# Moving the low-part weight split of six projection items from the Vector engine to GpSimd during the forgetting-attention phase

A Trainium2 kernel in raw Bass, reviewed for correctness before it was run.

## The reference

~~~python
import jax, jax.numpy as jnp
from jax import lax
import numpy as np
D_MODEL = 1024
BATCH = 1
SEQ = 1024
DEPTH = 1
D_MIX = D_MODEL
N_MIXERS = 4
GROUP_WIDTH = D_MIX // N_MIXERS
HEAD_DIM = 64
EPS = 1e-6
MASK_VALUE = -1e30
FOX_HEADS = GROUP_WIDTH // HEAD_DIM
FOX_BLOCK = 128
SSD_HEADS = GROUP_WIDTH // HEAD_DIM
SSD_GROUPS = 2
SSD_STATE = 64
SSD_CONV = 4
SSD_CHUNK = 128
SSD_CONV_DIM = GROUP_WIDTH + 2 * SSD_GROUPS * SSD_STATE
GLA_HEADS = 4
GLA_KEY_DIM = GROUP_WIDTH // 2
GLA_HEAD_K = GLA_KEY_DIM // GLA_HEADS
GLA_HEAD_V = GROUP_WIDTH // GLA_HEADS
GLA_GATE_RANK = 16
GLA_TAU = 16.0
GLA_CHUNK = 64
HGRN_HEADS = 4
HGRN_EXPAND = 64
HGRN_FDIM = HGRN_HEADS * HGRN_EXPAND
HGRN_HEAD_V = GROUP_WIDTH // HGRN_HEADS
HGRN_CHUNK = 16
N_MEM = 256
XA_HEADS = 4
XA_HEAD_DIM = D_MODEL // XA_HEADS
D_FF = 256 * ((8 * D_MODEL // 3 + 255) // 256)
FFN_CONV = 3
IN_SPLITS = (
    GROUP_WIDTH, GROUP_WIDTH, GROUP_WIDTH, FOX_HEADS,
    GROUP_WIDTH, SSD_CONV_DIM, SSD_HEADS,
    GLA_KEY_DIM, GLA_KEY_DIM, GROUP_WIDTH, GLA_GATE_RANK, GROUP_WIDTH,
    HGRN_FDIM, HGRN_FDIM, GROUP_WIDTH, GROUP_WIDTH,
)
D_IN = sum(IN_SPLITS)
kernel_name = 'hybrid_fox_ssd_gla_hgrn2_block'
def rms_norm(x, w):
    xf = x.astype(jnp.float32)
    y = xf * lax.rsqrt(jnp.mean(xf * xf, axis=-1, keepdims=True) + EPS)
    return (y * w.astype(jnp.float32)).astype(x.dtype)
def split_columns(t, sizes):
    cuts = np.cumsum(np.asarray(sizes))[:-1].tolist()
    return jnp.split(t, cuts, axis=-1)
def causal_depthwise_conv(x, w, bias):
    k_width, c = w.shape
    y = lax.conv_general_dilated(
        x, w[:, None, :].astype(x.dtype), window_strides=(1,), padding=((k_width - 1, 0),),
        dimension_numbers=('NWC', 'WIO', 'NWC'), feature_group_count=c)
    return y + bias.astype(y.dtype)
def scan_chunk_states(d_state, decay):
    def step(s, inp):
        ds, g = inp
        return s * g + ds, s
    s0 = jnp.zeros_like(d_state[:, 0])
    _, s_in = lax.scan(step, s0, (jnp.moveaxis(d_state, 1, 0), jnp.moveaxis(decay, 1, 0)))
    return jnp.moveaxis(s_in, 0, 1)
def chunked_gated_linear_attention(q, k, v, log_decay, chunk):
    b, t, h, dk = q.shape
    dv = v.shape[-1]
    n = t // chunk
    f32 = jnp.float32
    q = q.astype(f32).reshape(b, n, chunk, h, dk)
    k = k.astype(f32).reshape(b, n, chunk, h, dk)
    v = v.astype(f32).reshape(b, n, chunk, h, dv)
    g_cs = jnp.cumsum(log_decay.astype(f32).reshape(b, n, chunk, h, dk), axis=2)
    q_dec = q * jnp.exp(g_cs)
    k_inv = k * jnp.exp(-g_cs)
    k_end = k * jnp.exp(g_cs[:, :, -1:] - g_cs)
    causal = jnp.tril(jnp.ones((chunk, chunk), bool))
    att = jnp.where(causal, jnp.einsum('bnihd,bnjhd->bnhij', q_dec, k_inv), 0.0)
    o = jnp.einsum('bnhij,bnjhv->bnihv', att, v)
    d_state = jnp.einsum('bnjhd,bnjhv->bnhdv', k_end, v)
    s_in = scan_chunk_states(d_state, jnp.exp(g_cs[:, :, -1])[..., None])
    o = o + jnp.einsum('bnihd,bnhdv->bnihv', q_dec, s_in)
    return o.reshape(b, t, h, dv)
def forgetting_attention(q, k, v, f_logit, q_norm, k_norm, o_norm):
    b, t, _ = q.shape
    q = rms_norm(q.reshape(b, t, FOX_HEADS, HEAD_DIM), q_norm)
    k = rms_norm(k.reshape(b, t, FOX_HEADS, HEAD_DIM), k_norm)
    v = v.reshape(b, t, FOX_HEADS, HEAD_DIM)
    cum_log_f = jnp.cumsum(jax.nn.log_sigmoid(f_logit.astype(jnp.float32)), axis=1)
    cum_log_f = jnp.transpose(cum_log_f, (0, 2, 1))
    scale = HEAD_DIM ** -0.5
    pos = jnp.arange(t)
    outs = []
    for start in range(0, t, FOX_BLOCK):
        end = start + FOX_BLOCK
        logits = jnp.einsum('bqhd,bkhd->bhqk', q[:, start:end], k[:, :end]).astype(jnp.float32) * scale
        logits = logits + cum_log_f[:, :, start:end, None] - cum_log_f[:, :, None, :end]
        causal = pos[start:end, None] >= pos[None, :end]
        probs = jax.nn.softmax(jnp.where(causal, logits, MASK_VALUE), axis=-1)
        outs.append(jnp.einsum('bhqk,bkhd->bqhd', probs.astype(v.dtype), v[:, :end]))
    o = rms_norm(jnp.concatenate(outs, axis=1), o_norm)
    return o.reshape(b, t, GROUP_WIDTH)
def ssd_chunked_scan(x, dt, a, bm, cm):
    b, t, h, p = x.shape
    n = t // SSD_CHUNK
    rep = h // bm.shape[2]
    cs = (b, n, SSD_CHUNK)
    bh = jnp.repeat(bm.astype(jnp.float32), rep, axis=2).reshape(*cs, h, SSD_STATE)
    ch = jnp.repeat(cm.astype(jnp.float32), rep, axis=2).reshape(*cs, h, SSD_STATE)
    xdt = (x * dt[..., None]).reshape(*cs, h, p)
    a_cs = jnp.cumsum((dt * a).reshape(*cs, h), axis=2)
    causal = jnp.tril(jnp.ones((SSD_CHUNK, SSD_CHUNK), bool))[:, :, None]
    seg = a_cs[:, :, :, None, :] - a_cs[:, :, None, :, :]
    decay = jnp.where(causal, jnp.exp(jnp.where(causal, seg, 0.0)), 0.0)
    scores = jnp.einsum('bnihs,bnjhs->bnijh', ch, bh) * decay
    y = jnp.einsum('bnijh,bnjhp->bnihp', scores, xdt)
    to_end = jnp.exp(a_cs[:, :, -1:, :] - a_cs)
    d_state = jnp.einsum('bnjhs,bnjhp->bnhps', bh * to_end[..., None], xdt)
    s_in = scan_chunk_states(d_state, jnp.exp(a_cs[:, :, -1, :])[..., None, None])
    y = y + jnp.einsum('bnihs,bnhps->bnihp', ch * jnp.exp(a_cs)[..., None], s_in)
    return y.reshape(b, t, h, p)
def mamba2_mixer(z, xbc, dt_raw, conv_w, conv_b, dt_bias, a_log, d_skip, g_norm):
    b, t, _ = z.shape
    f32 = jnp.float32
    xbc = jax.nn.silu(causal_depthwise_conv(xbc, conv_w, conv_b))
    xs, bm, cm = split_columns(xbc, (GROUP_WIDTH, SSD_GROUPS * SSD_STATE, SSD_GROUPS * SSD_STATE))
    xs = xs.reshape(b, t, SSD_HEADS, HEAD_DIM).astype(f32)
    dt = jax.nn.softplus(dt_raw.astype(f32) + dt_bias.astype(f32))
    a = -jnp.exp(a_log.astype(f32))
    y = ssd_chunked_scan(xs, dt, a, bm.reshape(b, t, SSD_GROUPS, SSD_STATE),
                         cm.reshape(b, t, SSD_GROUPS, SSD_STATE))
    y = y + xs * d_skip.astype(f32)[:, None]
    y = y.reshape(b, t, GROUP_WIDTH) * jax.nn.silu(z.astype(f32))
    y = rms_norm(y.reshape(b, t, SSD_GROUPS, GROUP_WIDTH // SSD_GROUPS),
                 g_norm.reshape(SSD_GROUPS, GROUP_WIDTH // SSD_GROUPS))
    return y.reshape(b, t, GROUP_WIDTH).astype(z.dtype)
def gla_mixer(q, k, v, gate_lr, r, w_gate_up, b_gate, o_norm):
    b, t, _ = q.shape
    log_alpha = jax.nn.log_sigmoid((gate_lr @ w_gate_up + b_gate).astype(jnp.float32)) / GLA_TAU
    shp = (b, t, GLA_HEADS, GLA_HEAD_K)
    o = chunked_gated_linear_attention(q.reshape(shp) * GLA_HEAD_K ** -0.5, k.reshape(shp),
                                       v.reshape(b, t, GLA_HEADS, GLA_HEAD_V), log_alpha.reshape(shp), GLA_CHUNK)
    o = rms_norm(o, o_norm).reshape(b, t, GROUP_WIDTH)
    return (o * jax.nn.silu(r.astype(jnp.float32))).astype(q.dtype)
def hgrn2_mixer(q, f_logit, inp, g, lower_bound, o_norm):
    b, t, _ = q.shape
    z = f_logit.astype(jnp.float32)
    lb = lower_bound.astype(jnp.float32)
    log_f = jnp.log(lb + (1.0 - lb) * jax.nn.sigmoid(z))
    one_minus_f = (1.0 - lb) * jax.nn.sigmoid(-z)
    shp = (b, t, HGRN_HEADS, HGRN_EXPAND)
    o = chunked_gated_linear_attention(q.reshape(shp), one_minus_f.reshape(shp),
                                       inp.reshape(b, t, HGRN_HEADS, HGRN_HEAD_V), log_f.reshape(shp), HGRN_CHUNK)
    o = rms_norm(o, o_norm).reshape(b, t, GROUP_WIDTH)
    return (o * jax.nn.silu(g.astype(jnp.float32))).astype(q.dtype)
def memory_cross_attention(h, mem_n, w_q, w_kv, w_o, q_norm, k_norm):
    b, t, _ = h.shape
    m = mem_n.shape[1]
    q = rms_norm((h @ w_q).reshape(b, t, XA_HEADS, XA_HEAD_DIM), q_norm)
    k, v = jnp.split(mem_n @ w_kv, 2, axis=-1)
    k = rms_norm(k.reshape(b, m, XA_HEADS, XA_HEAD_DIM), k_norm)
    v = v.reshape(b, m, XA_HEADS, XA_HEAD_DIM)
    logits = jnp.einsum('bthd,bmhd->bhtm', q, k).astype(jnp.float32) * XA_HEAD_DIM ** -0.5
    probs = jax.nn.softmax(logits, axis=-1).astype(v.dtype)
    o = jnp.einsum('bhtm,bmhd->bthd', probs, v).reshape(b, t, D_MODEL)
    return o @ w_o
def conv_glu_ffn(h, w_up, conv_w, conv_b, w_down):
    gate, val = jnp.split(h @ w_up, 2, axis=-1)
    gate = causal_depthwise_conv(gate, conv_w, conv_b)
    return (jax.nn.silu(gate) * val) @ w_down
def setup_inputs(seed: int = 0) -> dict:
    key = jax.random.key(seed)
    ks = iter(jax.random.split(key, 48))
    f32 = jnp.float32
    L = DEPTH
    def nrm(shape, scale):
        return jax.random.normal(next(ks), shape, f32) * scale
    def gain(shape):
        return 1.0 + nrm(shape, 0.02)
    def unif(shape, lo, hi):
        return jax.random.uniform(next(ks), shape, f32, lo, hi)
    x = nrm((BATCH, SEQ, D_MODEL), 1.0)
    mem = nrm((BATCH, N_MEM, D_MODEL), 1.0)
    ln_mix = gain((L, D_MODEL))
    w_in = nrm((L, D_MODEL, D_IN), D_MODEL ** -0.5)
    w_out = nrm((L, D_MIX, D_MODEL), D_MIX ** -0.5)
    fox_f_bias = unif((L, FOX_HEADS), 1.0, 4.0)
    fox_qn = gain((L, HEAD_DIM))
    fox_kn = gain((L, HEAD_DIM))
    fox_on = gain((L, HEAD_DIM))
    ssd_conv_w = nrm((L, SSD_CONV, SSD_CONV_DIM), SSD_CONV ** -0.5)
    ssd_conv_b = nrm((L, SSD_CONV_DIM), 0.02)
    dt0 = jnp.exp(unif((L, SSD_HEADS), float(np.log(1e-3)), float(np.log(1e-1))))
    ssd_dt_bias = dt0 + jnp.log(-jnp.expm1(-dt0))
    ssd_a_log = jnp.log(unif((L, SSD_HEADS), 1.0, 16.0))
    ssd_d = gain((L, SSD_HEADS))
    ssd_norm = gain((L, GROUP_WIDTH))
    gla_w_g2 = nrm((L, GLA_GATE_RANK, GLA_KEY_DIM), GLA_GATE_RANK ** -0.5)
    gla_b_g2 = nrm((L, GLA_KEY_DIM), 0.02)
    gla_norm = gain((L, GLA_HEAD_V))
    hgrn_lb_logits = nrm((L, HGRN_FDIM), 0.5)
    hgrn_norm = gain((L, HGRN_HEAD_V))
    ln_xattn = gain((L, D_MODEL))
    mem_norm = gain((D_MODEL,))
    xa_wq = nrm((L, D_MODEL, D_MODEL), D_MODEL ** -0.5)
    xa_wkv = nrm((L, D_MODEL, 2 * D_MODEL), D_MODEL ** -0.5)
    xa_wo = nrm((L, D_MODEL, D_MODEL), D_MODEL ** -0.5)
    xa_qn = gain((L, XA_HEAD_DIM))
    xa_kn = gain((L, XA_HEAD_DIM))
    ln_ffn = gain((L, D_MODEL))
    ffn_w_up = nrm((L, D_MODEL, 2 * D_FF), D_MODEL ** -0.5)
    ffn_conv_w = nrm((L, FFN_CONV, D_FF), FFN_CONV ** -0.5)
    ffn_conv_b = nrm((L, D_FF), 0.02)
    ffn_w_down = nrm((L, D_FF, D_MODEL), D_FF ** -0.5)
    return {
        'x': x, 'mem': mem, 'ln_mix': ln_mix, 'w_in': w_in, 'w_out': w_out,
        'fox_f_bias': fox_f_bias, 'fox_qn': fox_qn, 'fox_kn': fox_kn, 'fox_on': fox_on,
        'ssd_conv_w': ssd_conv_w, 'ssd_conv_b': ssd_conv_b, 'ssd_dt_bias': ssd_dt_bias,
        'ssd_a_log': ssd_a_log, 'ssd_d': ssd_d, 'ssd_norm': ssd_norm,
        'gla_w_g2': gla_w_g2, 'gla_b_g2': gla_b_g2, 'gla_norm': gla_norm,
        'hgrn_lb_logits': hgrn_lb_logits, 'hgrn_norm': hgrn_norm,
        'ln_xattn': ln_xattn, 'mem_norm': mem_norm, 'xa_wq': xa_wq, 'xa_wkv': xa_wkv,
        'xa_wo': xa_wo, 'xa_qn': xa_qn, 'xa_kn': xa_kn,
        'ln_ffn': ln_ffn, 'ffn_w_up': ffn_w_up, 'ffn_conv_w': ffn_conv_w,
        'ffn_conv_b': ffn_conv_b, 'ffn_w_down': ffn_w_down,
    }
def reference(x, mem, ln_mix, w_in, w_out, fox_f_bias, fox_qn, fox_kn, fox_on,
              ssd_conv_w, ssd_conv_b, ssd_dt_bias, ssd_a_log, ssd_d, ssd_norm,
              gla_w_g2, gla_b_g2, gla_norm, hgrn_lb_logits, hgrn_norm,
              ln_xattn, mem_norm, xa_wq, xa_wkv, xa_wo, xa_qn, xa_kn,
              ln_ffn, ffn_w_up, ffn_conv_w, ffn_conv_b, ffn_w_down):
    mem_n = rms_norm(mem, mem_norm)
    s = jax.nn.softmax(hgrn_lb_logits.astype(jnp.float32), axis=0)
    lower_bounds = jnp.concatenate([jnp.zeros_like(s[:1]), jnp.cumsum(s[1:], axis=0)], axis=0)
    lower_bounds = jnp.clip(lower_bounds, 0.0, 1.0 - 1e-6)
    for l in range(DEPTH):
        h = rms_norm(x, ln_mix[l])
        (fq, fk, fv, ff, sz, sxbc, sdt, gq, gk, gv, ga, gr, hq, hf, hi, hg) = split_columns(h @ w_in[l], IN_SPLITS)
        y_fox = forgetting_attention(fq, fk, fv, ff + fox_f_bias[l], fox_qn[l], fox_kn[l], fox_on[l])
        y_ssd = mamba2_mixer(sz, sxbc, sdt, ssd_conv_w[l], ssd_conv_b[l], ssd_dt_bias[l],
                             ssd_a_log[l], ssd_d[l], ssd_norm[l])
        y_gla = gla_mixer(gq, gk, gv, ga, gr, gla_w_g2[l], gla_b_g2[l], gla_norm[l])
        y_hgrn = hgrn2_mixer(hq, hf, hi, hg, lower_bounds[l], hgrn_norm[l])
        mixed = jnp.concatenate([y_fox.astype(x.dtype), y_ssd.astype(x.dtype),
                                 y_gla.astype(x.dtype), y_hgrn.astype(x.dtype)], axis=-1)
        x = x + mixed @ w_out[l]
        x = x + memory_cross_attention(rms_norm(x, ln_xattn[l]), mem_n, xa_wq[l], xa_wkv[l],
                                       xa_wo[l], xa_qn[l], xa_kn[l])
        x = x + conv_glu_ffn(rms_norm(x, ln_ffn[l]), ffn_w_up[l], ffn_conv_w[l], ffn_conv_b[l], ffn_w_down[l])
    return x
_drawn_inputs = setup_inputs
def setup_inputs(seed=0):
    import zlib
    import numpy as np
    out = dict(_drawn_inputs(seed))
    spreads = {}
    factors = {'fox_qn': 6.85,
     'fox_kn': 7.451,
     'fox_on': 7.083,
     'ssd_conv_b': 5.288,
     'ssd_d': 8.0,
     'ssd_norm': 6.986,
     'gla_b_g2': 8.0,
     'gla_norm': 8.0,
     'hgrn_norm': 8.0,
     'ln_xattn': 8.0,
     'mem_norm': 8.0,
     'xa_qn': 8.0,
     'xa_kn': 8.0,
     'ln_ffn': 5.084,
     'ffn_conv_b': 6.63}
    for name, (base, spread) in spreads.items():
        noise = np.random.default_rng([zlib.crc32(name.encode()), seed]).standard_normal(out[name].shape)
        drawn = base * np.exp(spread * noise) if base else spread * noise
        out[name] = __import__('jax').numpy.asarray(drawn.astype(out[name].dtype))
    for name, factor in factors.items():
        out[name] = (out[name] * factor).astype(out[name].dtype)
    return out
~~~

## The kernel before

This version passed the check below.

Parts that the change does not touch are left out, as marked.

~~~python
from contextlib import ExitStack
import concourse.bass as bass
from concourse import mybir
F32 = mybir.dt.float32
F32R = mybir.dt.float32r
ACT = mybir.ActivationFunctionType
ALU = mybir.AluOpType
AX = mybir.AxisListType
P = 128
D = 1024
T = 1024
KT = D // P
NT = T // P
NW = 512
EPS = 1e-6
LN_EXP = "natural_log_exp_and_others"
N_MEM = 256
XA_HEADS = 4
XA_DIM = D // XA_HEADS
D_FF = 2816
NF = D_FF // P
class Phase:
# ... lines 23 to 29 left out
    def sem(self, s):
        one = self.sem_stack.enter_context(self.nc.semaphore(f"{self.name}_{s}"))
        self.sems.append(one)
        return one
    def early_sem(self, s):
        one = self.early_stack.enter_context(self.nc.semaphore(f"{self.name}_{s}"))
# ... lines 36 to 40 left out
    def sb(self, s, shape, dtype=F32):
        return self.stack.enter_context(self.nc.sbuf_tensor(f"{self.name}_{s}", shape, dtype))
    def ps(self, s, shape):
        return self.stack.enter_context(self.nc.psum_tensor(f"{self.name}_{s}", shape, F32))
# ... lines 45 to 69 left out
NEG = -1e30
N_PAR = 7 + 4 + 10 + 4
OFF_FOX, OFF_FF = 0, 768
OFF_SZ, OFF_SX, OFF_DT = 772, 1028, 1540
OFF_GQ, OFF_GV, OFF_GA, OFF_GR = 1544, 1800, 2056, 2072
OFF_HQ = 2328
HALF_SEQ = [(0, 0), (1, 0), (0, 1), (1, 1)]
# ... lines 77 to 80 left out
FOX_ITEMS = [OFF_FOX + P * j for j in range(6)]
SSD_ITEMS = [OFF_SZ + P * j for j in range(2)] + [OFF_SX + P * j for j in range(4)]
GLA_ITEMS = [OFF_GQ + P * j for j in range(4)] + [OFF_GR + P * j for j in range(2)]
HGRN_ITEMS = [OFF_HQ + P * j for j in range(8)]
COLS = [None] + HGRN_ITEMS + FOX_ITEMS + SSD_ITEMS + GLA_ITEMS
N_ITEMS = len(COLS)
H0, F0, S0, G0 = 1, 9, 15, 21
PAD = 4
SW = PAD + T
SMALL, W1, A, B = 0, 1, 2, 8
MX0 = 16
SLOT_OF = [SMALL] + [B + j for j in range(8)] + [MX0 + j for j in range(6)] + [B + j for j in range(6)] + [A + j for j in range(6)]
DT_ROW, GA_ROW = 32, 64
CH_GLA, CH_HGRN = 64, 16
def spread(first, last, counts):
    out, m = [], first
    for c in counts:
        out.append((m, m + c))
        m += c
    assert m == last
    return out
_HG = spread(2 * F0, 2 * S0, [2, 2, 2, 2] + [1, 1, 1, 1, 0, 0, 0, 0])
HG_PREP, HG_TILE = _HG[:4], _HG[4:]
def in_two(spans):
    return spans[0::2], spans[1::2]
def begun(span):
    return -(-span[0] // KT), -(-span[1] // KT)
_FX = spread(2 * S0 * KT, 2 * G0 * KT, [6, 6, 5, 5, 5, 5] + [2, 2] * 16)
FOX_PRE, (FOX_A, FOX_B) = _FX[:6], in_two(_FX[6:])
_SD = spread(2 * G0, 2 * N_ITEMS, [2, 2, 1, 1] + [1] * 6 + [0] * 2)
SSD_CONV, SSD_CHUNK = _SD[:4], _SD[4:]
KV_ITEMS = 4 * KT // 2
MEM_STATS, MEM_TR = NT - 3, NT - 2
def mixers_block(nc, cst, a, SL, MX, HH, HL, x, FCW, FCB):
    RAW, PART = 2, 2
    ident, eps, one = cst["ident"], cst["eps"], cst["one"]
    with Phase(nc, "mix") as ph:
        sem, sb = ph.sem, ph.sb
        WR = sb("wr", [P, RAW, KT, P])
        WH = sb("wh", [P, PART, KT, P], F32R)
        WL = sb("wl", [P, PART, KT, P], F32R)
        R10 = sb("scratch", [P, 2560])
        ST = sb("st", [P, NT, 3, 36])
        NEGQ = sb("negq", [P, P])
        NEGK = sb("negk", [P, P])
        M64 = sb("m64", [P, P])
        M16 = sb("m16", [P, P])
        BM = sb("bm", [P, 4, 64])
        BO64 = sb("bo64", [P, P])
        BO128 = sb("bo128", [P, P])
        HM4 = sb("hm4", [P, 4])
        HM2 = sb("hm2", [P, 2])
        CM8 = sb("cm8", [P, 8])
        PB = sb("pb", [P, 3])
        NWT = sb("nwt", [P, 8])
        CWS = sb("cws", [P, 4, 4])
        CBS = sb("cbs", [P, 4])
        DSK = sb("dsk", [P, 2])
        WG2 = sb("wg2", [P, P])
        BG2 = sb("bg2", [P, 1])
        NM = sb("nm", [P, 32])
        SUM = sb("sum", [P, 32])
        RIN = sb("rin", [P, 32])
        BT = sb("bt", [P, P])
        INV = BT
        MST = sb("mst", [P, 3, 2])
        NST = sb("nst", [P, 3, NT])
        S_SSD = sb("s_ssd", [P, 4, 64])
        ED = sb("ed", [P, 2, 64])
        gb = [ph.ps(f"gb{i}", [P, NW]) for i in range(2)]
        M = [ph.ps(f"m{i}", [P, NW]) for i in range(6)]
        M3 = [m[:].rearrange("p (a b) -> p a b", b=P) for m in M]
        data = lambda s: SL[:, s, PAD:SW] if s < MX0 else MX[:, s - MX0, :]
        tile = lambda s, i: data(s)[:, i * P:(i + 1) * P]
        w_loaded = [sem(f"w_loaded{i}") for i in range(RAW)]
        x_loaded = [ph.early_sem(f"x_loaded{i}") for i in range(NT)]
        made = {}
# ... lines 158 to 173 left out
        VT = SL[:, A:A + 2, :].rearrange("p a b -> p (a b)")[:, 0:2 * T].rearrange("p (t c) -> p t c", c=256)
        SC = [data(A + 2), data(A + 3), data(A + 4), data(B + 6)]
        CB = [data(A + 5), data(W1), data(MX0 + 4), data(MX0 + 5)]
        FQ, FK, FV = MX0, MX0 + 2, MX0 + 4
        PTS = [R10[:, NW * i:NW * (i + 1)] for i in range(4)]
        PAIRS = [(hp, i) for hp in range(2) for i in range(NT)]
        PIECES = [(u, c, hh) for u, (hp, i) in enumerate(PAIRS) for c in range(i // 4 + 1) for hh in range(2)]
        CUM = lambda hp: [("cum", 2 * hp + hh, h) for hh in range(2) for h in range(2)]
        CUM_AT = lambda u: CUM(1)[u - 1:u] if 1 <= u <= 4 else []
        GROUPS = CUM(0)
# ... lines 184 to 188 left out
        D_, SCD, EA = scr[:, 0:512], [scr[:, 512:1024], scr[:, 1024:1536]], scr[:, 1536:2048]
        CA, XDT, XDTE = data(W1)[:, 0:512], data(W1)[:, 512:768], data(W1)[:, 768:1024]
        CMC = [R10[:, 256 * i:256 * i + 256].rearrange("p (g t) -> p g t", g=2) for i in range(2)]
        QX = R10[:, 0:512].rearrange("p (h t) -> p h t", h=4)
        ATT = [R10[:, 512 + 512 * i:1024 + 512 * i].rearrange("p (h t) -> p h t", h=4) for i in range(2)]
        VK = [R10[:, 1536 + 512 * i:2048 + 512 * i].rearrange("p (a c) -> p a c", c=P) for i in range(2)]
        MEM_LN, MEM_SQ = R10[:, 512:1536], R10[:, 1536:2560]
        S_GLA = S_SSD[:].rearrange("p a b -> p (a b)")
        work = SL[:, W1:W1 + 5, :].rearrange("p a b -> p (a b)")
        VX = work[:, 0:2048].rearrange("p (h c d) -> p h c d", h=4, c=8)
        S_HG = work[:, 2048:2048 + 2304].rearrange("p (q c e) -> p q c e", q=2, c=9)
        XS, XSQ, LNX = (data(A), data(A + 1)), data(A + 2), data(A + 3)
        UNITS = []
# ... lines 202 to 211 left out
        def _(sp):
# ... lines 213 to 220 left out
            with nc.allow_non_contiguous_dma(reason="narrow column groups and parameter columns"):
                for row, off, n in narrow:
                    sp.dma_start(WR[:, 0, :, row:row + n], w[:, off:off + n].rearrange("(k p) c -> p k c", p=P))\
                      .then_inc(w_loaded[0], 16)
                x_tile(3)
                for n in range(1, RAW):
                    sp.dma_start(WR[:, n, :, :], w[:, COLS[n]:COLS[n] + P].rearrange("(k p) c -> p k c", p=P))\
                      .then_inc(w_loaded[n], 16)
                for i in range(4, NT):
# ... lines 230 to 245 left out
                assert len(par) == N_PAR
            for n in range(RAW, N_ITEMS):
                sp.wait_ge(E("g_lo"), n - RAW + 1)
                sp.dma_start(WR[:, n % RAW, :, :], w[:, COLS[n]:COLS[n] + P].rearrange("(k p) c -> p k c", p=P))\
                  .then_inc(w_loaded[n % RAW], 16)
                if n in (F0, F0 + 1, F0 + 2, F0 + 3):
                    with nc.allow_non_contiguous_dma(reason="parameter columns of the feed-forward part"):
# ... lines 253 to 255 left out
            sp.wait_ge(E("ffn_params"), 64)
            for j in range(KV_ITEMS):
                n, (c, kk) = N_ITEMS + j, divmod(j, KT // 2)
                if j == 0:
                    sp.wait_ge(E("conv_out"), 4)
                    for t in range(2):
                        sp.dma_start(data(B + 6 + t), a["mem"][0, t * P:(t + 1) * P, :]).then_inc(E("mem_loaded"), 16)
                    sp.dma_start(MEM_LN, a["mem_norm"].partition_broadcast(P)).then_inc(E("mem_loaded"), 16)
                sp.wait_ge(E("g_lo"), n - RAW + 1)
                sp.dma_start(two_rows(WR, n % RAW), a["xa_wkv"][0][2 * kk * P:2 * (kk + 1) * P, c * NW:(c + 1) * NW]
                             .rearrange("(k p) c -> p k c", p=P)).then_inc(w_loaded[n % RAW], 16)
        @block.gpsimd
        def _(pool):
# ... lines 269 to 273 left out
            pool.memset(one, 1.0).then_inc(E("consts"), 1)
            link(pool.memset(WR[:, 0, :, :], 0.0))
            link(pool.memset(PB[:], 1.0))
            link(pool.memset(PB[:, 1:2], 0.0))
# ... lines 278 to 307 left out
                keep(m[:], ALU.is_ge, w - 1, [[w, n]], -1)
            pool.memset(S_SSD[:], 0.0).then_inc(E("masks"), 1)
            pool.memset(R10[:, 512:1536], 0.0).then_inc(E("att_zero"), 1)
            pool.wait_ge(E("h_prep"), 2)
            pool.memset(work[:, 2048:2048 + 2304], 0.0).then_inc(E("s_zero"), 1)
            for i in range(NT):
                if i >= 1:
                    pool.wait_ge(E("h_att"), i)
                for p in range(2):
                    pool.tensor_tensor(QX[:, 2 * p:2 * p + 2, :], tile(B + p, i).unsqueeze(1).to_broadcast([P, 2, P]),
                                       HM2[:].unsqueeze(2).to_broadcast([P, 2, P]), ALU.mult).then_inc(E("h_qx"), 1)
                pool.wait_ge(E("h_vk"), i + 1)
                for h in range(4):
                    if i >= 1:
                        pool.wait_ge(E("h_ds"), 4 * (i - 1) + h + 1)
                    v = VK[i % 2][:, h // 2, 64 * (h % 2):64 * (h % 2) + 64]
                    pool.tensor_tensor(VX[:, h, :, :], v.unsqueeze(1).to_broadcast([P, 8, 64]),
                                       CM8[:].unsqueeze(2).to_broadcast([P, 8, 64]), ALU.mult).then_inc(E("h_vx"), 1)
            pool.wait_ge(E("mixed"), 2)
            link(pool.memset(R10[:, 0:512], 0.0))
            pool.wait_ge(E("conv_out"), 4)
            for c in range(NT):
                if c >= 2:
                    pool.wait_ge(E("s_g"), c - 1)
                for g in range(2):
                    q = slice(64 * g, 64 * g + 64)
                    pool.tensor_copy(CMC[c % 2][q, g, :], tile(B + 5, c)[q, :]).then_inc(E("cmc"), 1)
                    pool.wait_ge(E("cmc"), 2 * c + g + 1)
            pool.wait_ge(E("mixed"), 3)
            pool.memset(R10[:, 512:1536], 0.0).then_inc(E("att_zero"), 1)
            pool.wait_ge(E("gla_q"), 1)
            for i in range(NT):
                if i >= 1:
                    pool.wait_ge(E("a_att"), i)
                pool.tensor_tensor(QX, tile(A, i).unsqueeze(1).to_broadcast([P, 4, P]),
                                   HM4[:].unsqueeze(2).to_broadcast([P, 4, P]), ALU.mult).then_inc(E("a_qx"), 1)
        @block.scalar
        def _(act):
            link = own(act, "act_own")
            act.preload_act_table_set(LN_EXP)
            def hi(n):
                if n >= N_ITEMS + KV_ITEMS:
                    return
                act.wait_ge(w_loaded[n % RAW], 16 * (n // RAW + (3 if n % RAW == 0 else 1)))
                if n >= PART:
                    act.wait_ge(E("g_mm"), halves_until_done(n - PART))
                act.activation(WH[:, n % PART, :, :], WR[:, n % RAW, :, :], ACT.Copy).then_inc(E("g_hi"), 1)
            next_out = [0]
            def copy_out(upto):
                while next_out[0] < upto:
                    m = next_out[0]
                    n, h = half_at(m)
                    if h == 0 and n == G0:
                        act.wait_ge(E("mixed"), 2)
                    act.wait_ge(E("g_mm"), m + 1)
                    act.activation(half(data(SLOT_OF[n]), h), gb[m % 2][:], ACT.Copy).then_inc(E("g_ev"), 1)
                    next_out[0] += 1
            def halves(m0, m1):
                for m in range(m0, m1):
                    copy_out(m)
                    if m % 2 == 0 and m >= 2:
                        hi(m // 2 + 1)
            def kv_out(c):
                for t in range(2):
                    act.wait_ge(E("g_mm"), 2 * (N_ITEMS + (c + 1) * KT // 2) - 1 + t)
                    act.activation(half(data(B + 2 * (c // 2) + t), c % 2), gb[t][:], ACT.Copy).then_inc(E("g_ev"), 1)
            def kv(j0, j1):
                for j in range(j0, j1):
                    if j % (KT // 2) == 0 and j:
                        kv_out(j // (KT // 2) - 1)
                    hi(N_ITEMS + j + 1)
            def memory_stats():
                act.preload_act_table_set(LN_EXP)
# ... lines 381 to 424 left out
            for i in range(NT):
# ... lines 426 to 428 left out
                if i in (1, 2):
                    hi(i - 1)
            halves(0, 3)
            copy_out(3)
            act.wait_ge(E("params"), 16 * N_PAR)
# ... lines 434 to 439 left out
            def gate(k, z, th):
                act.activation(th, z, ACT.Tanh, scale=0.5).then_inc(E("gate_th"), 1)
            halves(3, 2 * F0)
            copy_out(2 * F0)
            for i in range(NT):
# ... lines 445 to 448 left out
            for p in range(2):
                halves(*HG_PREP[2 * p])
                act.wait_ge(E("hg_abs"), p + 1)
                link(act.activation(a0, a0, ACT.Exp, scale=-1.0))
# ... lines 453 to 455 left out
                act.activation(a0, a2, ACT.Exp).then_inc(E("hg_e1"), 1)
                halves(*HG_PREP[2 * p + 1])
                act.wait_ge(E("hg_q"), p + 1)
                act.activation(a0, a2, ACT.Exp, scale=-1.0).then_inc(E("hg_e2"), 1)
# ... lines 460 to 479 left out
            for j in range(6):
                rstd(2 * j)
                rstd(2 * j + 1)
                if j < 5:
                    squares(2 * j + 2)
                    squares(2 * j + 3)
                halves(*begun(FOX_PRE[j]))
                for i in (2 * j, 2 * j + 1):
                    if i < NT:
# ... lines 489 to 517 left out
            for u, (hp, i) in enumerate(PAIRS):
                for g in range(i // 4 + 1):
                    probs_out(u, g)
                for entry in CUM_AT(u):
                    cum_out(entry)
                new = range(*begun((FOX_A[u][0], FOX_B[u][1])))
                for m in new:
                    copy_out(m)
                if u + 1 < len(PAIRS):
                    fox_exp(u + 1)
                for m in new:
                    halves(m, m + 1)
            copy_out(2 * G0)
            act.wait_ge(E("mixed"), 1)
            act.preload_act_table_set(LN_EXP)
# ... lines 533 to 535 left out
            for t in range(4):
                halves(*SSD_CONV[t])
                act.wait_ge(E("half_w"), 1)
                if t >= 2:
# ... lines 540 to 545 left out
            for c in range(NT):
                halves(*SSD_CHUNK[c])
                if c == MEM_TR:
                    copy_out(2 * N_ITEMS)
                act.wait_ge(E("s_seg"), c + 1)
                if c >= 1:
# ... lines 552 to 606 left out
            squares(22)
            squares(23)
            kv(12, 14)
            rstd(22)
            rstd(23)
            kv(14, 15)
            act.wait_ge(E("n_out"), 24)
            for p in range(2):
                gate(4 + p, data(A + 4 + p), data(B + 6 + p))
            kv_out(3)
        @block.vector
        def _(dve):
            link = own(dve, "dve_own")
            def halves(m0, m1):
                for m in range(m0, m1):
                    if m % 2 == 0 and m >= 2:
                        lo(m // 2 + 1)
            def lo(n):
                if n >= N_ITEMS + KV_ITEMS:
                    return
                dve.wait_ge(E("g_hi"), n + 1)
                dve.tensor_tensor(WL[:, n % PART, :, :], WR[:, n % RAW, :, :], WH[:, n % PART, :, :], ALU.subtract)\
                   .then_inc(E("g_lo"), 1)
            def kv(j0, j1):
                for j in range(j0, j1):
                    lo(N_ITEMS + j + 1)
            def norms(u0, u1):
                for u in range(u0, u1):
                    src, w, _, _, rs = UNITS[u]
                    dve.wait_ge(E("n_rs"), u + 1)
                    dve.scalar_tensor_tensor(src, src, NWT[:, w:w + 1], rs, ALU.mult, ALU.mult).then_inc(E("n_out"), 1)
            def gate(k, z, th, y):
                dve.wait_ge(E("gate_th"), k + 1)
                link(dve.scalar_tensor_tensor(z, th, 1.0, z, ALU.add, ALU.mult))
                dve.scalar_tensor_tensor(y, z, 0.5, y, ALU.mult, ALU.mult).then_inc(E("gated"), 1)
            def x_scale(i):
                dve.wait_ge(x_loaded[i], 16)
# ... lines 644 to 648 left out
            def x_lo(i):
                for g in range(2):
                    dve.wait_ge(E("x_hi"), 2 * i + g + 1)
                    part = (slice(None), slice(4 * g, 4 * g + 4), slice(i * P, (i + 1) * P))
                    dve.tensor_tensor(HL[part], M3[2 + (2 * i + g) % 4], HH[part], ALU.subtract).then_inc(E("x_lo"), 1)
            dve.wait_ge(E("ln_loaded"), 16)
            x_scale(0)
            for i in range(NT):
# ... lines 657 to 659 left out
                if i in (1, 2):
                    lo(i - 1)
            halves(0, 3)
            r = slice(0, 64)
            x, t1, t2, e = (v[r] for v in (data(SMALL), data(W1), mx(4), mx(6)))
# ... lines 665 to 674 left out
            dve.wait_ge(E("sm_a"), 1)
            link(dve.scalar_tensor_tensor(t1, t1, 0.0, e, ALU.min, ALU.subtract))
            link(dve.tensor_scalar(t2, t1, PB[r, 2:3], None, ALU.mult))
            dve.wait_ge(E("restart"), 1)
            link(dve.tensor_tensor_scan(x, MX[r, 5, :], t2, 0.0, ALU.mult, ALU.add))
            chunks = lambda v, ch: v.rearrange("p (c i) -> p c i", i=ch)
            ends = lambda v, ch: chunks(v, ch)[:, :, ch - 1:ch].to_broadcast([v.shape[0], T // ch, ch])
            dve.tensor_tensor(chunks(t2, P), ends(x, P), chunks(x, P), ALU.subtract).then_inc(E("sm_te"), 1)
            dve.wait_ge(E("sm_we"), 1)
            link(dve.scalar_tensor_tensor(t2, t1, -1.0, t2, ALU.mult, ALU.mult))
            dve.tensor_scalar(t1, t1, -1.0, None, ALU.mult).then_inc(E("sm_rows"), 1)
            halves(3, 2 * F0)
            a0, a1, a2, a3 = (data(A + j) for j in range(4))
            link(dve.memset(a3, 1.0))
            link(dve.memset(SL[:, A + 3, PAD:SW:CH_HGRN], 0.0))
            for p in range(2):
                z, q, kin = data(B + 2 + p), data(B + p), data(A + 4 + p)
                dve.wait_ge(E("g_ev"), 2 * F0)
                dve.scalar_tensor_tensor(a0, z, -1.0, z, ALU.mult, ALU.max).then_inc(E("hg_abs"), 1)
                halves(*HG_PREP[2 * p])
                dve.wait_ge(E("hg_ln"), p + 1)
                link(dve.scalar_tensor_tensor(a1, z, 0.0, a0, ALU.min, ALU.subtract))
                link(dve.tensor_tensor(z, a1, z, ALU.subtract))
                dve.tensor_tensor_scan(a2, a3, a1, 0.0, ALU.mult, ALU.add).then_inc(E("hg_cum"), 1)
                dve.wait_ge(E("hg_e1"), p + 1)
                link(dve.tensor_copy(ED[:, p, :], SL[:, A, PAD + CH_HGRN - 1:SW:CH_HGRN]))
                dve.tensor_tensor(q, q, a0, ALU.mult).then_inc(E("hg_q"), 1)
                halves(*HG_PREP[2 * p + 1])
                dve.wait_ge(E("hg_e2"), p + 1)
                link(dve.tensor_tensor(kin, z, a0, ALU.mult))
                link(dve.tensor_copy(a1[:, 0:64], SL[:, A + 2, PAD + CH_HGRN - 1:SW:CH_HGRN]))
                dve.tensor_tensor(chunks(a2, CH_HGRN), a1[:, 0:64].unsqueeze(2).to_broadcast([P, 64, CH_HGRN]),
                                  chunks(a2, CH_HGRN), ALU.subtract).then_inc(E("hg_te"), 1)
                dve.wait_ge(E("hg_e3"), p + 1)
                dve.tensor_tensor(z, z, a2, ALU.mult).then_inc(E("h_prep"), 1)
            dve.wait_ge(E("att_zero"), 1)
            dve.wait_ge(E("s_zero"), 1)
            for i in range(NT):
# ... lines 713 to 715 left out
                dve.copy_predicated(ATT[i % 2], M16[:].bitcast(mybir.dt.uint32).unsqueeze(1).to_broadcast([P, 4, P]),
                                    M3[1]).then_inc(E("h_am"), 1)
                halves(*HG_TILE[i])
                for p in range(2):
                    dve.wait_ge(E("h_ds"), 4 * i + 2 * p + 2)
                    if i >= 1:
                        dve.wait_ge(E("h_y"), 2 * (i - 1) + p + 1)
                    for c in range(8):
                        n = 8 * i + c
                        for hh in range(2):
                            q = slice(64 * hh, 64 * hh + 64)
                            m = 16 * (2 * i + p) + 2 * c + hh
                            if n >= 1 and c >= 1:
                                dve.wait_ge(E("h_s"), m - 1)
                            dve.scalar_tensor_tensor(S_HG[q, p, (n + 1) % 9, 64 * hh:64 * hh + 64],
                                                     S_HG[q, p, n % 9, 64 * hh:64 * hh + 64], ED[q, p, n:n + 1],
                                                     M[2 + 2 * p + hh][q, 64 * c:64 * c + 64], ALU.mult, ALU.add)\
                               .then_inc(E("h_s"), 1)
            for j in range(6):
                norms(2 * j, 2 * j + 2)
                halves(*begun(FOX_PRE[j]))
            for p in range(2):
                gate(p, data(B + 6 + p), data(FV + p), mx(6 + p))
            dve.wait_ge(E("gated"), 2)
            dve.nop().then_inc(E("mixed"), 1)
            dve.wait_ge(E("st_ev"), NT)
            dve.wait_ge(E("masks"), 1)
            def logits(u):
                hp, i = PAIRS[u]
                keys, sc = (i + 1) * P, SC[2 * (u % 2):2 * (u % 2) + 2]
                if u >= 2:
                    dve.wait_ge(E("p_tr"), group_of[(u - 2, PAIRS[u - 2][1] // 4, 1)] + 1)
                if i == 0:
                    dve.wait_ge(E("p_ev"), group_of[CUM(hp)[3]] + 1)
                for c in range(i // 4 + 1):
                    for hh in range(2):
                        h, m, w = 2 * hp + hh, piece_of[(u, c, hh)], min(NW, keys - c * NW)
                        dve.wait_ge(E("sc_mm"), m + 1)
                        dve.scalar_tensor_tensor(sc[hh][:, c * NW:c * NW + w], M[m % 3][:, 0:w], ST[:, i, 0, h:h + 1],
                                                 CB[h][:, c * NW:c * NW + w], ALU.add, ALU.subtract)\
                           .then_inc(E("sc_read"), 1)
            def maxima(u):
                i = PAIRS[u][1]
                keys = (i + 1) * P
                for hh in range(2):
                    n, sc = 2 * u + hh, SC[2 * (u % 2) + hh]
                    dve.wait_ge(E("sc_read"), piece_of[(u, i // 4, hh)] + 1)
                    link(dve.tensor_tensor(sc[:, keys - P:keys], sc[:, keys - P:keys], NEGQ[:], ALU.add))
                    dve.tensor_reduce(NM[:, n:n + 1], sc[:, 0:keys], AX.X, ALU.max, negate=True).then_inc(E("neg_max"), 1)
            def inverse_sums(u):
                dve.wait_ge(E("expd"), 2 * u + 2)
                dve.reciprocal(RIN[:, 2 * u:2 * u + 2], SUM[:, 2 * u:2 * u + 2]).then_inc(E("rin"), 1)
            def fox_out(u):
                hp, i = PAIRS[u]
                dve.wait_ge(E("av_mm"), u + 1)
                dve.tensor_copy(INV[:], M[5][:, P:2 * P]).then_inc(E("inv"), 1)
                dve.wait_ge(E("inv"), u + 1)
                dve.tensor_tensor(MX[:, hp, i * P:(i + 1) * P], M[5][:, 0:P], INV[:], ALU.mult).then_inc(E("av_ev"), 1)
            logits(0)
            maxima(0)
            late = range(0)
            for u in range(len(PAIRS)):
                if u:
                    fox_out(u - 1)
                if u + 1 < len(PAIRS):
                    logits(u + 1)
                inverse_sums(u)
                if u + 1 < len(PAIRS):
                    maxima(u + 1)
                for m in late:
                    halves(m, m + 1)
                late = range(*begun((FOX_A[u][0], FOX_B[u][1])))
            for m in late:
                halves(m, m + 1)
            fox_out(len(PAIRS) - 1)
            norms(12, 16)
            dve.wait_ge(E("n_out"), 16)
            dve.wait_ge(E("av_ev"), len(PAIRS))
            dve.nop().then_inc(E("mixed"), 1)
            for t in range(4):
                s = B + 2 + t
                y, th = mx(4 + t % 2), data(B + 6 + t % 2)
                halves(*SSD_CONV[t])
                dve.wait_ge(E("conv_in"), t + 1)
                for j in (2, 1):
                    link(dve.scalar_tensor_tensor(y, SL[:, s, PAD - 3 + j:PAD - 3 + j + T], CWS[:, t, j:j + 1], y,
                                                  ALU.mult, ALU.add))
                dve.scalar_tensor_tensor(y, SL[:, s, PAD - 3:PAD - 3 + T], CWS[:, t, 0:1], y, ALU.mult, ALU.add)\
                   .then_inc(E("conv_sum"), 1)
                dve.wait_ge(E("conv_th"), t + 1)
                dve.scalar_tensor_tensor(data(s), th, 1.0, y, ALU.add, ALU.mult).then_inc(E("conv_out"), 1)
            dve.wait_ge(E("conv_out"), 4)
            S = S_SSD
            for c in range(NT):
                sd = SCD[c % 2]
                halves(*SSD_CHUNK[c])
                dve.wait_ge(E("s_tr"), c + 1)
                if c >= 1:
# ... lines 814 to 821 left out
                dve.wait_ge(E("s_ab"), c + 1)
                link(dve.tensor_tensor(by_head(D_), M3[2], rows(0).to_broadcast([P, 4, P]), ALU.subtract))
                dve.tensor_tensor(by_head(D_), by_head(D_), NEGK[:].unsqueeze(1).to_broadcast([P, 4, P]), ALU.add)\
                   .then_inc(E("s_seg"), 1)
# ... lines 826 to 857 left out
                if c >= MEM_TR:
                    t = c - MEM_TR
                    for g in range(2):
                        dve.wait_ge(E("mem_hi"), 2 * t + g + 1)
                        dve.tensor_tensor(HL[:, 4 * g:4 * g + 4, t * P:(t + 1) * P],
                                          gb[g][:].rearrange("p (a b) -> p a b", b=P),
                                          HH[:, 4 * g:4 * g + 4, t * P:(t + 1) * P], ALU.subtract).then_inc(E("mem_lo"), 1)
            kv(0, 1)
            gate(2, data(B), data(B + 6), mx(2))
# ... lines 867 to 881 left out
            dve.wait_ge(E("gl_ln"), 1)
            link(dve.scalar_tensor_tensor(z, z, 0.0, u, ALU.min, ALU.subtract))
            dve.tensor_tensor_scan(u, kin, z, 0.0, ALU.mult, ALU.add).then_inc(E("gl_cum"), 1)
            kv(6, 7)
            dve.wait_ge(E("gl_e1"), 1)
            dve.wait_ge(E("g_ev"), 2 * N_ITEMS)
            link(dve.tensor_copy(ED[:, 0, 0:16], SL[:, B + 6, PAD + CH_GLA - 1:SW:CH_GLA]))
            dve.scalar_tensor_tensor(data(A), data(A), 32.0 ** -0.5, z, ALU.mult, ALU.mult).then_inc(E("gla_q"), 1)
# ... lines 890 to 894 left out
            dve.tensor_tensor(chunks(u, CH_GLA), z[:, 0:16].unsqueeze(2).to_broadcast([P, 16, CH_GLA]),
                              chunks(u, CH_GLA), ALU.subtract).then_inc(E("gl_te"), 1)
            kv(8, 9)
            dve.wait_ge(E("gl_e3"), 1)
            dve.tensor_tensor(k, k, u, ALU.mult).then_inc(E("gl_kend"), 1)
            kv(9, 11)
            S = lambda n: z[:, 256 * (n % 4):256 * (n % 4) + 256]
            DM = lambda n: u[:, 256 * (n % 2):256 * (n % 2) + 256]
# ... lines 903 to 927 left out
        def _(pe):
            def fill(s0, s1):
                for s in range(s0, s1):
                    m, k = divmod(s, KT)
                    n, h = half_at(m)
                    if k == 0 and h == 0:
                        pe.wait_ge(E("g_lo"), n + 1)
                    if k == 0 and m >= 2:
                        pe.wait_ge(E("g_ev"), m - 1)
                    mm = split_matmuls(pe, gb[m % 2][:], WH[:, n % PART, k, :], WL[:, n % PART, k, :],
                                       half(HH[:, k, :], h), half(HL[:, k, :], h), k == 0, k == KT - 1)
                    if k == KT - 1:
                        mm.then_inc(E("g_mm"), 1)
            def halves(m0, m1):
                fill(KT * m0, KT * m1)
            def kv(j0, j1):
                for j in range(j0, j1):
                    n, (c, kk) = N_ITEMS + j, divmod(j, KT // 2)
                    pe.wait_ge(E("g_lo"), n + 1)
                    if kk == 0:
                        pe.wait_ge(E("g_ev"), 2 * (N_ITEMS + c))
                    for t in range(2):
                        tok = slice(t * P, (t + 1) * P)
# ... lines 951 to 1037 left out
            for i in range(NT):
# ... lines 1039 to 1041 left out
                for p in range(2):
                    hgrn_outputs(i, p)
                    if i + 1 < NT:
                        hgrn_states(i + 1, p)
            pe.wait_ge(E("g_ev"), 2 * S0)
            for j in range(6):
                norms(2 * j, 2 * j + 2)
# ... lines 1049 to 1143 left out
            for c in range(NT):
                halves(*SSD_CHUNK[c])
                if c >= MEM_TR:
                    t = c - MEM_TR
                    pe.wait_ge(E("mem_sc"), t + 1)
                    pe.wait_ge(E("g_ev"), 2 * N_ITEMS)
                    for g in range(2):
                        if t == 1:
# ... lines 1152 to 1238 left out
def tail_block(nc, cst, a, x, out, XR, HH, HL, HALO, CW, CB, stored, SL, R0):
    RAW, RAW_X = 7, 3
    SLOT = SW * 4
    line = lambda at: -(-at // 256) * 256
    LOW, KEYS = R0, line(R0 + B * SLOT)
    HIGH = line(max(KEYS + 16 * 1024, R0 + (B + 4) * SLOT))
    place = nc.alloc_sbuf_tensor_at
    ITEMS = 4 * NF
    UP = 2 * NF
    HT = T // 2
    NTH = HT // P
    FRAW, FPART = 3, 3
    ident, eps = cst["ident"], cst["eps"]
    with Phase(nc, "tail") as ph:
# ... lines 1253 to 1265 left out
        XS = place("tail_xs", [P, 2, D], F32, offset=at)
        QT = place("tail_qt", [P, KT, P], F32, offset=at + 8 * kilo)
        LNB = place("tail_lnb", [P, D], F32, offset=at + 8 * kilo)
        PT = place("tail_pt", [P, 2, XA_HEADS, P], F32, offset=at + 12 * kilo)
        PR = place("tail_pr", [P, XA_HEADS, N_MEM], F32, offset=at + 16 * kilo)
        WR = place("tail_wr", [P, RAW, NW], F32, offset=at + 12 * kilo)
        G = place("tail_g", [P, HT + 2], F32, offset=at + 26 * kilo)
        WS = place("tail_ws", [P, XA_DIM], F32, offset=at + 26 * kilo)
        WK = place("tail_wk", [P, XA_DIM], F32, offset=at + 27 * kilo)
        SQ = place("tail_sq", [P, XA_DIM], F32, offset=at + 28 * kilo + 32)
# ... lines 1276 to 1282 left out
        SS, LG, RS, QSS, QLG, QRS, KSS, KLG, KRS, NM, SM, RI = (named[one] for one, _ in sizes)
        AHA = place("ff_aha", [P, 16, HT], F32R, offset=LOW)
        AHB = place("ff_ahb", [P, NF - 16, HT], F32R, offset=HIGH)
        AXS = place("ff_ax", [P, NF - 2 * KT, HT], F32R, offset=HIGH + 12 * kilo)
        FWH = [place(f"ff_wh{i}", [P, KT, P], F32R, offset=o) for i, o in
               enumerate((KEYS, KEYS + 8 * kilo, HIGH + 24 * kilo))]
        FWL = [place(f"ff_wl{i}", [P, KT, P], F32R, offset=o) for i, o in
               enumerate((KEYS + 4 * kilo, KEYS + 12 * kilo, HIGH + 28 * kilo))]
        FWR = [place(f"ff_wr{i}", [P, KT, P], F32, offset=o) for i, o in
               enumerate((at + 12 * kilo, at + 16 * kilo, at + 20 * kilo))]
        Y = XS[:, 0, :].rearrange("p (a b) -> p a b", b=HT)
        TH, AF = XS[:, 1, 0:HT], XS[:, 1, HT:2 * HT]
# ... lines 1295 to 1316 left out
        WQ, WX, WF = 2 * KT, 4 * KT, 6 * KT
# ... lines 1318 to 1324 left out
        Q_UNITS = [(0, 0)] + [u for t in range(NT - 1) for u in ((t + 1, 0), (t, 1))] + [(NT - 1, 1)]
        q_at = {u: m for m, u in enumerate(Q_UNITS)}
        q_bank = lambda t, c: 0 if (t, c) == (NT - 1, 1) else q_at[(t, c)] % 2
        X_WEIGHTS = {(NT - 2, 0): (WX, WX + 3), (NT - 2, 1): (WX + 3, WX + 6), (NT - 2, 2): (WX + 6, WX + KT),
                     (NT - 1, 2): (WX + KT, WX + 11), (NT, 0): (WX + 11, WX + 14), (NT, 2): (WX + 14, WX + 2 * KT)}
        X_UNITS = [(0, 0), (1, 0), (2, 0), (0, 1), (1, 1), (2, 1)] + [(t, c) for t in range(3, NT) for c in range(2)]
# ... lines 1331 to 1554 left out
        def _(dve):
            def lo(s):
                dve.wait_ge(w_hi, s + 1)
                dve.tensor_tensor(wl(s), raw(s), wh(s), ALU.subtract).then_inc(w_lo, 1)
            def add(c, t):
                dve.wait_ge(bank_done, NT * c + t + 1)
                xs = XR[:, t, c * NW:(c + 1) * NW]
                dve.tensor_tensor(xs, bank[t][:], xs, ALU.add).then_inc(added, 1)
            for s in range(2 * KT):
                if s < KT:
                    dve.wait_ge(src_hi, s + 1)
                    dve.tensor_tensor(HL[:, s, :], XR[:, s, :], HH[:, s, :], ALU.subtract).then_inc(src_lo, 1)
                lo(s)
            dve.wait_ge(gains_loaded, 32)
# ... lines 1569 to 1582 left out
            def tile_lo(v, i, banks):
                for g in range(2):
                    dve.wait_ge(hi_ready, 2 * v + g + 1)
                    dve.tensor_tensor(HL[quad(g, i)], banks(i, g), HH[quad(g, i)], ALU.subtract).then_inc(lo_ready, 1)
            def gain_scale(v, t, gains):
                dve.wait_ge(ln_loaded, 16 * gains)
# ... lines 1589 to 1632 left out
            def out_lo(i):
                for g in range(2):
                    dve.wait_ge(o_hi, 2 * i + g + 1)
                    dve.tensor_tensor(HL[quad(g, i)], bank3[6 + g], HH[quad(g, i)], ALU.subtract).then_inc(o_lo, 1)
            def x_add(m):
                t, c = X_UNITS[m]
# ... lines 1639 to 1706 left out
            for u in range(2):
                i0, g0 = u * ITEMS, u * NF
                for f in range(NF + 1):
# ... lines 1710 to 1732 left out
                    if f >= 1:
# ... lines 1734 to 1739 left out
                        dve.wait_ge(act_hi, gg + 1)
                        dve.tensor_tensor(al(g), AF, ah(g), ALU.subtract).then_inc(act_lo, 1)
                for n in range(2 * NF + 4, ITEMS):
                    f_lo_part(i0 + n)
# ... lines 1744 to 1967 left out
def build(nc, a, out):
    x, mem = a["x"][0], a["mem"][0]
    with ExitStack() as ctx:
        sb = lambda c, s, shape, dt=F32: c.enter_context(nc.sbuf_tensor(s, shape, dt))
        ident, ones, eps = sb(ctx, "ident", [P, P]), sb(ctx, "ones1", [P, 1]), sb(ctx, "eps", [P, 1])
        CW, CB = sb(ctx, "CW", [P, NF, 3]), sb(ctx, "CB", [P, NF])
        HALO = sb(ctx, "HALO", [P, NF, 2])
        stored = ctx.enter_context(nc.semaphore("stored"))
        cst = {"ident": ident[:], "eps": eps[:], "one": ones[:]}
        XR = sb(ctx, "XR", [P, NT, D])
        HH, HL = sb(ctx, "HH", [P, KT, T], F32R), sb(ctx, "HL", [P, KT, T], F32R)
        with ExitStack() as attn:
            slots_at = -(-nc.sbuf_base // 256) * 256
            sb(attn, "to_line", [P, (slots_at - nc.sbuf_base) // 4]) if slots_at > nc.sbuf_base else None
            SL = sb(attn, "slots", [P, 16, SW])
# ... lines 1983 to 1985 left out
def kernel(**inputs):
# ... lines 1987 to 1992 left out
    for name, value in inputs.items():
        arrays[f"in_{name}"] = _np.ascontiguousarray(value)
        args[name] = nc.dram_tensor(f"in_{name}", arrays[f"in_{name}"].shape, _mybir.dt.float32,
                                    kind="ExternalInput").ap()
    out = nc.dram_tensor("out", (1, T, D), _mybir.dt.float32, kind="ExternalOutput").ap()
# ... lines 1998 to 2000 left out
~~~

## The change

The Vector engine is the busy engine while the forgetting attention runs, and it also computes the low part of each weight (WR minus WH) for the projection items streamed in during that phase. The change gives the items in `POOL_LO` (16 to 21) to GpSimd, which is idle between the last HGRN tile and `mixed` 2. GpSimd waits for the same `g_hi` count, writes the same `WL` slot and raises the same `g_lo` semaphore, so the loader and the matmuls stay as they were. The Vector engine skips those items, and its `halves` calls in that phase are dropped.

~~~diff
--- before.py
+++ after.py
@@ -109,8 +109,9 @@
 FOX_PRE, (FOX_A, FOX_B) = _FX[:6], in_two(_FX[6:])
 _SD = spread(2 * G0, 2 * N_ITEMS, [2, 2, 1, 1] + [1] * 6 + [0] * 2)
 SSD_CONV, SSD_CHUNK = _SD[:4], _SD[4:]
 KV_ITEMS = 4 * KT // 2
+POOL_LO = range(S0 + 1, G0 + 1)
 MEM_STATS, MEM_TR = NT - 3, NT - 2
 def mixers_block(nc, cst, a, SL, MX, HH, HL, x, FCW, FCB):
     RAW, PART = 2, 2
     ident, eps, one = cst["ident"], cst["eps"], cst["one"]
@@ -322,8 +323,12 @@
                         pool.wait_ge(E("h_ds"), 4 * (i - 1) + h + 1)
                     v = VK[i % 2][:, h // 2, 64 * (h % 2):64 * (h % 2) + 64]
                     pool.tensor_tensor(VX[:, h, :, :], v.unsqueeze(1).to_broadcast([P, 8, 64]),
                                        CM8[:].unsqueeze(2).to_broadcast([P, 8, 64]), ALU.mult).then_inc(E("h_vx"), 1)
+            for n in POOL_LO:
+                pool.wait_ge(E("g_hi"), n + 1)
+                pool.tensor_tensor(WL[:, n % PART, :, :], WR[:, n % RAW, :, :], WH[:, n % PART, :, :], ALU.subtract)\
+                    .then_inc(E("g_lo"), 1)
             pool.wait_ge(E("mixed"), 2)
             link(pool.memset(R10[:, 0:512], 0.0))
             pool.wait_ge(E("conv_out"), 4)
             for c in range(NT):
@@ -621,9 +626,9 @@
                 for m in range(m0, m1):
                     if m % 2 == 0 and m >= 2:
                         lo(m // 2 + 1)
             def lo(n):
-                if n >= N_ITEMS + KV_ITEMS:
+                if n >= N_ITEMS + KV_ITEMS or n in POOL_LO:
                     return
                 dve.wait_ge(E("g_hi"), n + 1)
                 dve.tensor_tensor(WL[:, n % PART, :, :], WR[:, n % RAW, :, :], WH[:, n % PART, :, :], ALU.subtract)\
                    .then_inc(E("g_lo"), 1)
@@ -732,9 +737,8 @@
                                                      M[2 + 2 * p + hh][q, 64 * c:64 * c + 64], ALU.mult, ALU.add)\
                                .then_inc(E("h_s"), 1)
             for j in range(6):
                 norms(2 * j, 2 * j + 2)
-                halves(*begun(FOX_PRE[j]))
             for p in range(2):
                 gate(p, data(B + 6 + p), data(FV + p), mx(6 + p))
             dve.wait_ge(E("gated"), 2)
             dve.nop().then_inc(E("mixed"), 1)
@@ -772,22 +776,16 @@
                 dve.wait_ge(E("inv"), u + 1)
                 dve.tensor_tensor(MX[:, hp, i * P:(i + 1) * P], M[5][:, 0:P], INV[:], ALU.mult).then_inc(E("av_ev"), 1)
             logits(0)
             maxima(0)
-            late = range(0)
             for u in range(len(PAIRS)):
                 if u:
                     fox_out(u - 1)
                 if u + 1 < len(PAIRS):
                     logits(u + 1)
                 inverse_sums(u)
                 if u + 1 < len(PAIRS):
                     maxima(u + 1)
-                for m in late:
-                    halves(m, m + 1)
-                late = range(*begun((FOX_A[u][0], FOX_B[u][1])))
-            for m in late:
-                halves(m, m + 1)
             fox_out(len(PAIRS) - 1)
             norms(12, 16)
             dve.wait_ge(E("n_out"), 16)
             dve.wait_ge(E("av_ev"), len(PAIRS))
~~~

## The check

The check is the build for the chip, then a run in the instruction-level simulator with its race detector on. The run must end, and the outputs must be finite and agree with the reference within bounds. The ways it can end:

A. it passes
B. a data race: two accesses to the same memory (SBUF, PSUM or DRAM) that nothing orders, a PSUM bank conflict among them
C. a semaphore race: a wait that different increments can meet, or an increment or clear that is not ordered with a wait and can change what the wait sees
D. deadlock or hang: instructions wait on each other for ever, whether the build finds the cycle, the simulator stops, or the run times out
E. NaN or inf turns up in an output or on the way
F. wrong values: finite, but they differ from the reference by more than the check allows
G. a read of memory that was never written or still holds another tile's data, or an access out of bounds
H. the build refuses the kernel: no space, an operand or instruction that the hardware rules do not allow, or a check of the builder such as low-precision accumulation
I. the chip stops the program with an error

## The review, before the run

**Coverage of items.** `H0, F0, S0, G0 = 1, 9, 15, 21`, so `POOL_LO` is 16..21. The removed Vector calls covered m = 30..41. `lo(m // 2 + 1)` on even m gives exactly 16, 17, 18, 19, 20, 21. The Vector engine keeps 0..15, resumes with `lo(22)` at m = 42 in `SSD_CONV[0]`, and ends at item 42. The total is 16 + 6 + 21 = 43 increments, one per item. Nothing is lost or doubled.

**Deadlock.** GpSimd enters the new loop after its last `h_vx`. ACT issues hi(16) in `FOX_PRE[0]` and hi(21) at m = 40, in pair u = 12. All six waits can therefore be met before `mixed` 2, which GpSimd waits for next. Nothing in HGRN needs lo(16). Safe.

**Buffers WL, WR, WH.** hi(n) waits for `g_mm` of item n-2, and GpSimd waits `g_hi >= n + 1`. PE has therefore finished reading `WL[n % 2]`, and the earlier writer of that slot is ordered through PE. The load of WR reaches GpSimd through ACT's `w_loaded` wait. At the handback, lo(22) on the Vector engine follows lo(20) through `g_mm >= 42`. Safe as long as each `g_lo` value means what its waiters assume.

**The semaphore g_lo.** This place deserves the least trust. It had one incrementing engine, whose queue order made value n + 1 mean "lo(0) to lo(n) are done". It now has two, so each handover needs a proof of order.

- Handover from lo(15) on Vector to lo(16) on GpSimd. GpSimd first passes `pool.wait_ge(E("h_ds"), 4 * (i - 1) + h + 1)` with i = 7, which is up to 28. PE can overwrite those banks for tile 6 only after the Vector engine's `h_s` of tile 5. The Vector engine issued lo(15) (m = 28, `HG_TILE[2]`) before that. The PE wait is in lines not shown, but the bank reuse requires it. Ordered.
- Handover from lo(21) on GpSimd to lo(22) on Vector. lo(22) waits only `g_hi >= 23`. hi(22) waits for load 22, which needs `g_lo >= 22 - RAW + 1 = 21`, meaning lo(20). It also waits for `g_mm` of item 20, count 42. Neither implies lo(21). The Vector engine's earlier waits (`n_out` 16, `av_ev` 16) come from ACT, PE and its own work. PE's fox fills end at slot `2 * G0 * KT`, before item 21, so no visible wait for `g_lo >= 22` stands before lo(22). GpSimd's only other constraint, `mixed` 2, gates GpSimd and not the Vector engine.

With numbers: at `g_lo` = 21, both GpSimd's lo(21) and the Vector engine's lo(22) may be pending. Either may raise the count to 22. Two waits use 22: PE before item 21 (`pe.wait_ge(E("g_lo"), n + 1)`), and SP before load 23, which overwrites `WR[:, 1]`. If lo(22) arrives first, PE reads stale `WL[:, 1]` and SP overwrites WR while GpSimd reads it.

In simulated time lo(21) should land long before, near pair 12, so values should come out right. A race detector working from ordering rather than timing sees a wait that two different increments can meet. Only hidden PE lines that start item 21 before the last fox norms would close this, and that would be contrary to the order in ACT and Vector.

**Dtypes and engine rules.** The operands are all SBUF, with F32 and F32R inputs and an F32R output, the same as on Vector. The Trainium skill's PSUM page bars GpSimd from PSUM, and none is touched. The remaining doubt is whether the builder takes F32R output on GpSimd.

**Numerics.** The subtraction is the same. The shared SBUF port with Vector costs time only.

Chances: A 24%, B 6%, C 59%, D 3%, E 1%, F 2%, G 1%, H 4%, I 0%.

Forecast: C

## The result

The version failed with a semaphore race.

~~~text
SemaphoreRace: DVE (I-2478) increments semaphore 114:mix_g_lo from 22 to 23 and is not ordered after SP (I-138)'s wait for it >= 22, which can be met by Pool (I-370) (incremented it to 22) and also by this update: on hardware the wait may pass after either.
~~~

## The repair

A later version passed the same check. Against the failing version:

~~~diff
--- before.py
+++ after.py
@@ -318,18 +318,19 @@
                     pool.tensor_tensor(QX[:, 2 * p:2 * p + 2, :], tile(B + p, i).unsqueeze(1).to_broadcast([P, 2, P]),
                                        HM2[:].unsqueeze(2).to_broadcast([P, 2, P]), ALU.mult).then_inc(E("h_qx"), 1)
                 pool.wait_ge(E("h_vk"), i + 1)
                 for h in range(4):
                     if i >= 1:
                         pool.wait_ge(E("h_ds"), 4 * (i - 1) + h + 1)
                     v = VK[i % 2][:, h // 2, 64 * (h % 2):64 * (h % 2) + 64]
                     pool.tensor_tensor(VX[:, h, :, :], v.unsqueeze(1).to_broadcast([P, 8, 64]),
                                        CM8[:].unsqueeze(2).to_broadcast([P, 8, 64]), ALU.mult).then_inc(E("h_vx"), 1)
+            pool.wait_ge(E("g_lo"), S0 + 1)
             for n in POOL_LO:
                 pool.wait_ge(E("g_hi"), n + 1)
                 pool.tensor_tensor(WL[:, n % PART, :, :], WR[:, n % RAW, :, :], WH[:, n % PART, :, :], ALU.subtract)\
                     .then_inc(E("g_lo"), 1)
             pool.wait_ge(E("mixed"), 2)
             link(pool.memset(R10[:, 0:512], 0.0))
             pool.wait_ge(E("conv_out"), 4)
             for c in range(NT):
                 if c >= 2:
@@ -781,18 +782,19 @@
                 if u:
                     fox_out(u - 1)
                 if u + 1 < len(PAIRS):
                     logits(u + 1)
                 inverse_sums(u)
                 if u + 1 < len(PAIRS):
                     maxima(u + 1)
             fox_out(len(PAIRS) - 1)
             norms(12, 16)
+            dve.wait_ge(E("g_lo"), G0 + 1)
             dve.wait_ge(E("n_out"), 16)
             dve.wait_ge(E("av_ev"), len(PAIRS))
             dve.nop().then_inc(E("mixed"), 1)
             for t in range(4):
                 s = B + 2 + t
                 y, th = mx(4 + t % 2), data(B + 6 + t % 2)
                 halves(*SSD_CONV[t])
                 dve.wait_ge(E("conv_in"), t + 1)
                 for j in (2, 1):
~~~

## Which parts matter

Each of these was run through the same check:

- only the part of the repair at lines 327 to 327 (from `for n in POOL_LO:`) of the failing version: failed with a semaphore race, as before
- only the part of the repair at lines 790 to 790 (from `dve.wait_ge(E("n_out"), 16)`) of the failing version: passed the check

## Why

**The fault.** `g_lo` counts finished weight splits, and its users take the value n + 1 to mean that items 0 to n are done. In the earlier version only the Vector engine raised it, so queue order guaranteed that meaning. After the change GpSimd raises it for `POOL_LO = range(S0 + 1, G0 + 1)`, which is items 16 to 21, and the Vector engine raises it for the rest. At the second handover, from item 21 to item 22, nothing keeps the two engines in order.

**The arithmetic.** GpSimd's split of item 21 raises the count to 22. The Vector engine's split of item 22 raises it once more, normally from 22 to 23. SP waits with `sp.wait_ge(E("g_lo"), n - RAW + 1)`. For n = 23 that is 23 - 2 + 1 = 22, which is the wait in the message. It protects `WR[:, 23 % 2]`, the slot that item 21 also uses.

**What the Vector engine waits for before item 22.** `lo(22)` has only `dve.wait_ge(E("g_hi"), n + 1)`, that is `g_hi >= 23`.

- ACT's `hi(22)` needs load 22. SP issues that load after `g_lo >= 21`, which covers item 20 only.
- `hi(22)` also waits on `g_mm` for item 20, through `halves_until_done(n - PART)`.
- Neither condition implies that GpSimd has finished item 21, or that SP has passed its wait for 22.
- Before the change `lo(21)` ran in the Vector engine's own queue, ahead of `lo(22)`. The skip `or n in POOL_LO` gives it to GpSimd and takes that order away; with the skip in place the removed `halves` calls would have issued nothing.

So two increments could bring the count to 22. In the run GpSimd came first ("Pool (I-370) (incremented it to 22)") and the Vector engine followed, "from 22 to 23". The tool refused this because the order came from timing and not from a dependency.

**The repair.** The run with only the Vector line, `dve.wait_ge(E("g_lo"), G0 + 1)`, passed. `G0 + 1` is 22. The line stands after `norms(12, 16)` and before the first `halves(*SSD_CONV[t])`, so it precedes `lo(22)` in the Vector queue. Once it passes, GpSimd's item 21 has already brought the count to 22, and the Vector increment can only make 23. This is a cure. It restores the meaning that 22 implies item 21 is finished, for SP's load and for PE's `pe.wait_ge(E("g_lo"), n + 1)` alike.

The other line, `pool.wait_ge(E("g_lo"), S0 + 1)`, guards the first handover, from item 15 on the Vector engine to item 16 on GpSimd. Alone it failed as before, and the version without it passed, so the check does not need it. That handover was already ordered. GpSimd's last `h_vx` trip waits for `h_ds` up to 28, and the Vector engine had issued `lo(15)` (m = 28, in `HG_TILE[2]`) much earlier. The PE lines that complete that chain are left out above. The line states the order explicitly.

**What stays open.** The message names SP's wait only. Whether PE's wait for 22 before item 21 would have been reported as well is not shown. Nothing shows a run in which the Vector engine's increment actually came first.

## On a chip

By the code, harm is possible but needs a long delay of GpSimd: if the Vector engine's item 22 reached the count of 22 first, SP could load over `WR[:, 1]` while GpSimd still reads it, and PE could read an unfinished `WL[:, 1]`, giving wrong values without an error. In the simulated run GpSimd came first, and item 21 is due around pair 12, well before item 22. This rests on the code and the tool message; no chip run is shown.

## The review in hindsight

The review was right. The deciding step was to treat each handover of `g_lo` between engines as something to prove, and to trace `lo(22)` back through `g_hi >= 23`, load 22 and `g_mm` of item 20 without meeting item 21. It named SP's wait for the value 22, before load 23, and the message names SP's wait for 22. It also expected GpSimd to be first in simulated time, which the message confirms.

Its judgement that the first handover was ordered is borne out by the partial run that passed without the GpSimd wait. Its leftover doubt about F32R output on GpSimd is also closed, since the repaired version keeps that instruction and passes.

## What to carry to other kernels

When work that raises a counting semaphore moves to a second engine, list every handover and show a dependency that puts the last increment of one engine before the first increment of the other. A total that adds up, and a timeline in which one engine is far ahead, do not give that order. Where no such dependency exists, one remedy is a wait, on the engine that takes over, for the count that the other must have reached; check that no other increment can meet that wait. Here the check passed with a single such wait.
